# A change to a kernel

A Trainium2 kernel in raw Bass. Each change is traced through the code before it is run; then its result is given, and at the end why.

## The inputs

From the reference program:

~~~python
D_MODEL = 1024
BATCH = 1
SEQ = 1024
DEPTH = 1
DEC_BATCH = 8
DEC_SEQ = 16
PAST_LEN = 256
CHUNK = 64
EPS = 1e-6
SSM_HEADS = 32
SSM_HEADDIM = 64
D_INNER = SSM_HEADS * SSM_HEADDIM
D_STATE = 128
SSM_GROUPS = 8
HEADS_PER_GROUP = SSM_HEADS // SSM_GROUPS
CONV_W = 4
CONV_DIM = D_INNER + 2 * SSM_GROUPS * D_STATE
GROUP_NORM_DIM = D_INNER // SSM_GROUPS
N_HEADS = 16
N_KV = 4
HEAD_DIM = 64
Q_PER_KV = N_HEADS // N_KV
WINDOW = 128
WIN_CHUNKS = WINDOW // CHUNK
ATTN_DIM = N_HEADS * HEAD_DIM
KV_DIM = N_KV * HEAD_DIM
ATTN_SCALE = HEAD_DIM ** -0.5
PEER_HEADS = 8
N_KEYS = 128
N_EXPERTS = N_KEYS * N_KEYS
PEER_TOPK = 16
D_KEY = 256
D_HALF = D_KEY // 2
PEER_BLOCK = 256
OFF_XBC = D_INNER
OFF_DT = OFF_XBC + CONV_DIM
OFF_Q = OFF_DT + SSM_HEADS
OFF_K = OFF_Q + ATTN_DIM
OFF_V = OFF_K + KV_DIM
OFF_GATE = OFF_V + KV_DIM
IN_DIM = OFF_GATE + 2 * D_MODEL
kernel_name = "hybrid_ssd_swa_peer_stream_step"
~~~

The reference program's inputs, by name, type and shape:

~~~text
x_prompt: float32 [1, 1024, 1024]
x_sample: float32 [8, 16, 1024]
cache_attn_k: float32 [1, 8, 128, 4, 64]
cache_attn_v: float32 [1, 8, 128, 4, 64]
state_conv: float32 [1, 8, 3, 4096]
state_ssm: float32 [1, 8, 32, 64, 128]
c_prompt: float32 [1, 1024]
c_sample: float32 [8, 1024]
ada_w: float32 [1, 1024, 6144]
ada_b: float32 [1, 6144]
norm1_g: float32 [1, 1024]
w_in: float32 [1, 1024, 9760]
conv_w: float32 [1, 4, 4096]
conv_b: float32 [1, 4096]
dt_bias: float32 [1, 32]
a_log: float32 [1, 32]
d_skip: float32 [1, 32]
ssm_norm_g: float32 [1, 2048]
attn_sinks: float32 [1, 16]
w_branch_ssm: float32 [1, 2048, 1024]
w_branch_attn: float32 [1, 1024, 1024]
w_out: float32 [1, 1024, 1024]
norm2_g: float32 [1, 1024]
peer_wq: float32 [1, 1024, 2048]
peer_keys: float32 [1, 8, 2, 128, 128]
peer_u: float32 [1, 16384, 1024]
peer_v: float32 [1, 16384, 1024]
final_g: float32 [1024]
~~~

## The kernel

This version passes the check below. Parts that the changes do not touch are left out, as marked.

~~~python
import concourse.bass as bass
from concourse import mybir
from contextlib import ExitStack
P = 128
D = 1024
KD = D // P
SEQ = 1024
NB, TS = 8, 16
T = SEQ + NB * TS
NT = T // P
HALF = P // 2
NC_ = 1 + NB
# ... lines 13 to 15 left out
CW = T // 3
# ... lines 17 to 23 left out
H, HD, N = 32, 64, 128
G, R = 8, 4
INNER, CONV = H * HD, H * HD + 2 * G * N
TAPS = 4
NKV, QH, DH = 4, 4, 64
# ... lines 29 to 32 left out
MZ, MG, MQ, MK, MX = INNER // P, 2 * D // P, ATTN // P, KV // P, CONV // P
TZ, TG, TQ = 0, MZ, MZ + MG
# ... lines 35 to 43 left out
ds = bass.ds
START = 1
AHEAD = 1
C_ID, C_ONE, C_TRI, C_STRI, C_NEG, C_AM, C_IOTA, C_BM = 0, 128, 256, 512, 768, 1024, 1280, 1408
C_N = C_BM + NB
L_ID, L_ONE, L_IOTA, L_N = 0, P, 2 * P, 3 * P
class Steps:
    def __init__(self, eng, sem, per_turn=0, turn=0, before=0):
        self.eng, self.sem, self.per_turn, self.turn = eng, sem, per_turn, turn
        self.before = self.n = before
    def step(self, ins):
        ins.then_inc(self.sem, 1)
        self.n += 1
    def wait(self):
        self.eng.wait_ge(self.sem, self.turn * self.per_turn + self.n + START)
    def link(self, ins):
        self.step(ins)
        self.wait()
    def close(self):
        assert self.n - self.before == self.per_turn, (self.n - self.before, self.per_turn)
# ... lines 64 to 70 left out
    def sb(name, shape, dt=F32):
        return ctx.enter_context(nc.sbuf_tensor(name, shape, dt))
    def pb(name, shape):
        return ctx.enter_context(nc.psum_tensor(name, shape, F32))
    def sem(name, n=None, at=START):
        got = [nc.alloc_semaphore(name if n is None else f"{name}{i}") for i in range(n or 1)]
        held.extend(got)
        for s in got:
            if at:
                starter = (nc.gpsimd, nc.vector, nc.scalar, nc.sync)[s.num % 4]
                starter.sem_inc(s, at)
        return got[0] if n is None else got
# ... lines 83 to 90 left out
    for which, at in ((0, KD), (1, 4 * KD)):
# ... lines 92 to 103 left out
        sb, pb, sem = open_(nc, ctx)
        c, w = sb("cond", [P, KD, NC_]), sb("ada_ring", [P, 2, MB, KD, P])
        cs, bias, g1 = per["cond"], per["ada_b"], per["norm_g"]
        conds = sb("fr_conds", [NC_, M, P])
        x, out = sb("n1_x", [P, KD, T]), sb("n1_out", [P, 2, T])
        sq, total, rs = sb("n1_sq", [P, 2, T]), sb("n1_total", [P, T]), sb("n1_rs", [P, NT])
# ... lines 110 to 112 left out
        w_in, mm, copied, x_in = sem("fr_w_in", 2), sem("fr_mm", 2), sem("fr_copied", 2), sem("fr_x_in", KD)
        squared, added, summed, rooted, rec_r, spread_r = (sem("fr_" + n) for n in ("squared", "added", "summed", "rooted", "rec", "spread"))
        turned, mod_r, normed, moved, hi_r, lo_r, chain = (sem("fr_" + n) for n in ("turned", "mod", "normed", "moved", "hi", "lo", "chain"))
        first_in, first_hi, first_lo = sem("fr_first_in", 2), sem("fr_first_hi"), sem("fr_first_lo")
        block = begin(nc, ctx)
        ident, ones = per["const"][:, C_ID:C_ID + P], per["const"][:, C_ONE:C_ONE + P]
# ... lines 119 to 249 left out
SPLIT = ((0, 0), (0, 1), (1, 0))
# ... lines 251 to 258 left out
        last = product3_step(nc, ps, w, x, kt, k)
    return last
def phase_projection(nc, io, per, h, scr, vec, w, w2, ps):
# ... lines 262 to 267 left out
    with ExitStack() as ctx:
        sb, pb, sem = open_(nc, ctx)
# ... lines 270 to 296 left out
        w_in, mm = sem("pr_w_in", 2, at=START + 16), [sem("pr_mm0", at=START + 1), sem("pr_mm1")]
# ... lines 298 to 372 left out
                last = nc.tensor.transpose(pv[:, b, at:at + NC_], mod_rows[m % 2][:, m // 2], per["const"][0:NC_, C_ID:C_ID + NC_])
# ... lines 374 to 442 left out
        def _(dve):
# ... lines 444 to 482 left out
            def convolve(i, more):
                ch = Steps(dve, chains, 12, i, before=1)
                for s in range(2):
# ... lines 486 to 496 left out
                    for j in range(TAPS):
                        for _, src, dst in views:
                            if j == 0:
                                ins = nc.vector.tensor_scalar(dst(bufs[0]), src(0), cwt[:, s, 0:1], cwt[:, s, TAPS:TAPS + 1], ALU.mult, ALU.add)
                            else:
                                ins = nc.vector.scalar_tensor_tensor(out=dst(bufs[j]), in0=src(j), scalar=cwt[:, s, j:j + 1], in1=dst(bufs[j - 1]), op0=ALU.mult, op1=ALU.add)
# ... lines 503 to 510 left out
            with dve.Fori(0, XT - 1) as i:
                convolve(i, True)
            convolve(XT - 1, False)
            decays_to_end()
def ssd_groups(nc, io, per, scr, vec, h):
    LAST = NT - 1
    CH = 18
    W = R * HD
# ... lines 519 to 524 stand in the diff
        h0 = sb("sd_h0", [P, NB, W])
        hp = sb("sd_h", [P, W])
        vg = sb("sd_vec", [P, 2, 4, NT, R])
        skip, gain = sb("sd_skip", [P, G, 2]), sb("sd_gain", [P, G, 2])
        sg = sb("sd_skip_gain", [P, 2, 2, 2])
        y, rs = sb("sd_y", [P, 2, 2, T]), sb("sd_rs", [P, NT])
        sq = zT
# ... lines 532 to 538 stand in the diff
        psR = pb("sd_psR", [P, 2, 512])
        psF = pb("sd_psF", [P, 512])
        fw, fw2 = sb("sd_gate_w", [P, KD, P]), [sb("sd_gate_w_" + n, [P, 2, KD, P], F32R) for n in ("hi", "lo")]
        fo = sb("sd_gate_out", [P, 2, CW])
        fw_in, fw_hi, fw_lo = sem("sd_fw_in"), sem("sd_fw_hi", 2), sem("sd_fw_lo", 2)
        f_mm, f_out, f_st = sem("sd_f_mm"), sem("sd_f_out"), sem("sd_f_st", 2)
        x_in, z_in, h_in = sem("sd_in", 2), sem("sd_z_in"), sem("sd_h_in")
        small = sem("sd_small")
        vg_ready = sem("sd_vg", 2)
# ... lines 548 to 555 stand in the diff
        block = begin(nc, ctx)
# ... lines 557 to 616 stand in the diff
                pe.wait_ge(xdt_r[q], u + START)
                pe.wait_ge(bk_r[q], u + START)
                pe.wait_ge(mt_r[q], u + START)
                for j in range(2):
                    nc.tensor.transpose(psT[:, q, j * P:(j + 1) * P], xT[:, s, j, at], ident)
                nc.tensor.transpose(psT[:, q, 2 * P:3 * P], bT[:, s, at], ident)
                mm(psT[:, q, 3 * P:4 * P], bT[:, s, at], cT[:, s, at], start=True, stop=True).then_inc(tr[q], 1)
                pq, n = previous(i, s, c)
                pe.wait_ge(seg_r[pq], n + START)
                pe.wait_ge(ea_r[pq], n + START)
# ... lines 627 to 648 stand in the diff
                pe.wait_ge(y_read[q], u + START)
                pe.wait_ge(h_done[q], u + START)
                if c == LAST:
                    pe.wait_ge(h_in, i * 32 + (s + 1) * 16 + START)
                elif c > 0:
                    pq, n = previous(i, s, c)
                    pe.wait_ge(h_done[pq], n + START)
                for r in range(R):
                    o = psY[HD * (r % 2):HD * (r % 2) + HD, q, (r // 2) * P:(r // 2 + 1) * P]
                    if c == LAST:
                        for b in range(NB):
                            t = slice(b * TS, (b + 1) * TS)
                            mm(o[:, t], h0[:, b, r * HD:(r + 1) * HD], cts[:, q, r, t], start=(b == 0), stop=False, skip_group_check=True)
                    elif c > 0:
# ... lines 663 to 687 stand in the diff
                pe.wait_ge(rec_r, g + 1 + START)
                for n in range(first, end):
                    a, w = COLS[n]
                    if n >= 2:
                        pe.wait_ge(used_r, g * NV + n - 1 + START)
# ... lines 693 to 721 stand in the diff
                    act.wait_ge(f_mm, g * 2 * PIECES - (1 - j) * PIECES + START)
                nc.scalar.copy(fw2[0][:, j], fw[:]).then_inc(fw_hi[j], 1)
            def take_gates(i, s, n):
                g, b = i * 2 + s, n % 2
                act.wait_ge(f_mm, g * 2 * PIECES + n + 1 + START)
                act.wait_ge(f_st[b], (g * PIECES + n // 2) * 16 + START)
                nc.scalar.copy(fo[:, b], psF[:, 0:CW]).then_inc(f_out, 1)
                act.wait_ge(f_out, g * 2 * PIECES + n + 1 + START)
                m, at = n // PIECES, slice(n % PIECES * CW, (n % PIECES + 1) * CW)
                act.dma_start(scr["plain"][ds(g * 2 + (TG + m), 1), :, at].rearrange("m p t -> p (m t)"), fo[:, b]).then_inc(f_st[b], 16)
# ... lines 732 to 772 stand in the diff
            for s in range(2):
                act.wait_ge(y_st[s], G // 2 * 16 + START)
            act.wait_ge(hs_st, G * 16 + START)
            act.wait_ge(hp_st, G * 16 + START)
        @block.gpsimd
        def _(pool):
# ... lines 779 to 786 stand in the diff
                            pool.wait_ge(x_in[s], i * 64 + 64 + START)
                        nc.gpsimd.tensor_tensor(cts[:, q], cT[:, s, at].unsqueeze(1).to_broadcast([P, R, P]), ea[:, q], ALU.mult).then_inc(cts_r[q], 1)
# ... lines 789 to 796 stand in the diff
                v.reciprocal(rs[:], rs[:]).then_inc(rec_r, 1)
            def normalize(i, s, n):
                g = i * 2 + s
                a, w = COLS[n]
# ... lines 801 to 806 stand in the diff
                ins.then_inc(used_r, 1)
# ... lines 808 to 914 stand in the diff
def phase_attention(nc, io, per, scr):
    SCALE = DH ** -0.5
    LAST = NT - 1
    K2 = 2 * P
    with ExitStack() as ctx:
        sb, pb, sem = open_(nc, ctx)
        qT, kT = sb("at_qT", [DH, 2, QH, T]), sb("at_kT", [DH, 2, T])
# ... lines 922 to 932 left out
        psT = pb("at_psT", [P, 2, QH * P])
        psO = pb("at_psO", [P, 2, QH * P])
        small, qk_in, kv_in, qs_r = sem("at_small"), sem("at_qk_in", 2), sem("at_kv_in", 2), sem("at_qsr", 2)
        s_r, m_r, nm_r, es_r, p_r, pn_r, pt_r, ptc_r, o_r, oc_r = (
            sem("at_" + n, 2) for n in ("sr", "mr", "nmr", "esr", "pr", "pnr", "ptr", "ptcr", "or", "ocr"))
        chain, o_st, copied = sem("at_chain"), sem("at_ost", 2), sem("at_kout")
# ... lines 939 to 1105 left out
                    def normalize(c):
                        q, u = tile_(s, c)
                        u = i * NT + u
                        ks = columns(c)
                        n = ks.stop - ks.start
                        dve.wait_ge(p_r[q], u + 1 + START)
                        dve.wait_ge(es_r[q], u + 1 + START)
                        ch.link(vv.tensor_tensor(den[:, q], den[:, q], es[:, q], ALU.add))
                        ch.link(vv.reciprocal(den[:, q], den[:, q]))
                        vv.tensor_tensor(pr[:, q, :, ks], pr[:, q, :, ks], den[:, q].unsqueeze(2).to_broadcast([P, QH, n]), ALU.mult).then_inc(pn_r[q], 1)
# ... lines 1116 to 1130 left out
        sb, pb, sem = open_(nc, ctx)
# ... lines 1132 to 1136 left out
        x_in, x_hi, x_lo, m_hi, m_lo = sem("br_x_in", 2), sem("br_x_hi"), sem("br_x_lo"), sem("br_m_hi"), sem("br_m_lo")
        w_in, w_hi, w_lo, mm, ex_in, opened, scaled, done, stored, gate_r = (
            sem("br_" + n, 2) for n in ("w_in", "w_hi", "w_lo", "mm", "ex_in", "opened", "scaled", "done", "stored", "gate_r"))
        squared, added, summed, rooted = (sem("br_" + n) for n in ("squared", "added", "summed", "rooted"))
        block = begin(nc, ctx)
        ones = per["const"][:, C_ONE:C_ONE + P]
        sq, total = x_new[:, 0], x_new[:, 1]
# ... lines 1144 to 1146 left out
        plain = lambda array, m: array[ds(m, 1)].rearrange("m p t -> p (m t)")
# ... lines 1148 to 1251 left out
            def step(j, i, s, after):
                pe.wait_ge(w_lo[s], i + (j * HALF_T + 1) + START)
                pe.wait_ge(scaled[s], i + j * HALF_T + START)
                for k in range(KD):
                    if j < 3:
                        pe.wait_ge(x_lo, j * KD + k + 1 + START)
                    else:
                        pe.wait_ge(m_lo, k + 1 + START)
                    for a, b in SPLIT:
                        for c in range(3):
                            last = nc.tensor.matmul(ps[:, s, c, 0:CW], w[a][:, s, k], x[j % 2][b][:, k, c * CW:(c + 1) * CW],
                                                    start=(k == 0 and (a, b) == SPLIT[0]), stop=(k == KD - 1 and (a, b) == SPLIT[-1]))
                last.then_inc(mm[s], 1)
# ... lines 1265 to 1279 left out
            def add_squares(m):
                dve.wait_ge(squared, m + 1 + START)
                if m > 1:
                    dve.wait_ge(added, m - 1 + START)
                v.tensor_tensor(total, total, sq, ALU.add).then_inc(added, 1)
# ... lines 1285 to 1335 left out
def phase_peer(nc, io, per, scr):
    with ExitStack() as ctx:
        per = dict(per, late=ctx.enter_context(nc.sbuf_tensor("late_const", [P, L_N], F32)))
        hd = [ctx.enter_context(nc.sbuf_tensor("hd_" + n, [P, KD, TD], F32R)) for n in ("hi", "lo")]
        rows = ctx.enter_context(nc.sbuf_tensor("h_rows", [P, ST, D], F32))
        at = ctx.enter_context(nc.sbuf_tensor("picked_at", [P, ST, HK], U32))
# ... lines 1342 to 1354 left out
        sb, pb, sem = open_(nc, ctx)
        x, out = sb("n2_x", [P, KD, T]), sb("n2_out", [P, 2, T])
        rps, pst = pb("n2_rstd", [P, TB]), pb("n2_pst", [P, 2, ST, P])
        late_in, x_in = sem("n2_late_in"), sem("n2_x_in", KD)
        spread_r, normed, chain, moved, scaled, made, rest, turned, kept = (
            sem("n2_" + n) for n in ("spread", "normed", "chain", "moved", "scaled", "made", "rest", "turned", "kept"))
# ... lines 1361 to 1448 left out
        sb, pb, sem = open_(nc, ctx)
# ... lines 1450 to 1465 left out
        k_in, w_hi, w_lo, mm, q_r, sc_mm, sc_r, done = (sem("pk_" + n, HALVES) for n in ("kin", "whi", "wlo", "mm", "qr", "scmm", "scr", "done"))
        chain, e_in, e_out, out_r, w_in = (sem("pk_" + n) for n in ("chain", "ein", "eout", "outr", "win"))
        tr, copied, ru_out = sem("pk_tr", 2), sem("pk_copied", 2), sem("pk_ruout", 2)
# ... lines 1469 to 1472 left out
        def tile_of(n, s, k):
            return ((n - 1) * 2 + s) * TURNS + k, k % RING, ((n - 1) * 2 + s) * (TURNS // RING) + k // RING
# ... lines 1475 to 1702 left out
    S = 4
    US, UP = NBAT // S, NBAT // 2
    with ExitStack() as ctx:
        sb, pb, sem = open_(nc, ctx)
# ... lines 1707 to 1711 left out
        hot_r, weighed, weighed_too, mm = (sem("gt_" + n, S) for n in ("hot", "weighed", "weighed_too", "mm"))
# ... lines 1713 to 1805 left out
        sb, pb, sem = open_(nc, ctx)
        acc_g = sb("ex_acc_rows", [P, ST, D])
        x_first = u[:].rearrange("p e k c -> p (e k c)")[:, 0:T].unsqueeze(1)
        fg, x_in, early_r = sb("fo_g", [P, KD]), sem("fo_xin", KD), sem("ex_early")
# ... lines 1810 to 1839 left out
                def load_gate(g):
                    for e in range(E):
                        sp.wait_ge(gated[e], g * GB + START)
                    sp.dma_start(gate[:].rearrange("p h e t -> p (h e t)"), scr["gate"][:, ds(g, 1)].rearrange("p g h e t -> p (g h e t)")).then_inc(gate_in, 16)
# ... lines 1844 to 2113 left out
        sb, pb, sem = open_(nc, ctx)
        x_rest = sb("fo_x", [P, KD - AHEAD, T])
        x = [x_first[:, k] for k in range(AHEAD)] + [x_rest[:, k] for k in range(KD - AHEAD)]
        sq, y, rstd = sb("fo_sq", [P, 2, T]), sb("fo_y", [P, KD, T]), sb("fo_rstd", [P, T])
        late = sb("fo_late", [P, 2, P])
        ps, pst = pb("fo_ps", [P, TB]), pb("fo_pst", [P, 2, ST * P])
        x_r, y_st, y_r = sem("fo_xr"), sem("fo_yst"), sem("fo_yr")
        turned, scaled = sem("fo_turned"), sem("fo_scaled")
        squared, summed, rooted, rec_r = (sem("fo_" + n) for n in ("sq", "sum", "root", "rec"))
        block = begin(nc, ctx)
        ident, ones = per["late"][:, L_ID:L_ID + P], per["late"][:, L_ONE:L_ONE + P]
# ... lines 2125 to 2179 left out
    io = dict(io, **outs)
    with ExitStack() as ctx:
        sb, pb, sem = open_(nc, ctx)
        dram = lambda name, shape: nc.dram_tensor(name, shape, F32, kind="Internal").ap()
        scr = {
            "plain": dram("scr_plain", [NPLAIN, P, T]), "xbc": dram("scr_xbc", [MX, P, T]),
            "vd": dram("scr_vd", [P, NT, KV + H]), "ynorm": dram("scr_ynorm", [INNER // P, P, T]),
            "attn": dram("scr_attn", [ATTN // P, P, T]), "merged": dram("scr_merged", [KD, P, T]), "branch": dram("scr_branch", [KD, P, T]),
            "x1": dram("scr_x1", [KD, P, T]), "gate": dram("scr_gate", [P, N_KEYS // GE, TD // HALF, GE, HALF]), "u_rows": dram("scr_u_rows", [N_KEYS * P, D]),
        }
        per = {"mod": sb("mod", [P, 6 * KD, NC_]), "rs2": sb("rs2", [P, NT]),
               "gain": sb("gain", [P, 2, KD, NC_]), "eps": sb("eps", [P, 1]),
               "cond": sb("cond_silu", [P, KD, NC_]), "ada_b": sb("ada_bias", [P, 6 * KD]), "norm_g": sb("norm_gains", [P, 2, KD])}
        nc.vector.memset(per["eps"][:], EPS)
        with nc.sbuf_tensor("const", [P, C_N], F32) as const:
# ... lines 2195 to 2243 left out
        "w_main": tiles(np.concatenate([cols(0, INNER), cols(off_g, 2 * D), cols(off_q, ATTN), cols(off_k, KV), cols(off_xbc, CONV)], 1)),
# ... lines 2245 to 2267 left out
    feed, io = {}, {}
    for name, v in arrays.items():
        feed["in_" + name] = np.ascontiguousarray(v)
        io[name] = nc.dram_tensor("in_" + name, feed["in_" + name].shape, F32, kind="ExternalInput").ap()
# ... lines 2272 to 2287 left out
~~~

## The check

Each version is built for the chip and then run in the instruction-level simulator with its race detector on. The run must end, and the outputs must be finite and agree with the reference within bounds. A version can fail by a data race, a semaphore race, a deadlock, NaN or inf, wrong values, a read of memory that it has not written, or a refusal by the build. The simulator fills memory that was never written with NaN and refuses most reads of bytes that still belong to an earlier tile.

## Change 1, to the kernel above

~~~diff
--- before.py
+++ after.py
@@ -519,6 +519,7 @@
     FP = KD * len(SPLIT)
     PIECES = T // CW
     F = FP * PIECES
+    PAIRS = NB // 2
     with ExitStack() as ctx:
         sb, pb, sem = open_(nc, ctx)
         xT, bT, cT, zT = sb("sd_xT", [P, 2, 2, T]), sb("sd_bT", [P, 2, T]), sb("sd_cT", [P, 2, T]), sb("sd_zT", [P, 2, T])
@@ -532,7 +533,8 @@
         xdt, xe, bk = sb("sd_xdt", [P, 2, W]), sb("sd_xe", [P, 2, W]), sb("sd_bk", [P, 2, N])
         seg, ea, cts = (sb("sd_" + n, [P, 2, R, P]) for n in ("seg", "ea", "cts"))
         dec = mt = seg
-        xeb = sb("sd_xeb", [P, 2, W])
+        xe_own, bk_own, ea_own = sb("sd_xe_own", [P, W]), sb("sd_bk_own", [P, N]), sb("sd_ea_own", [P, NB, R])
+        bkb = sb("sd_bkb", [P, 2, 2, N])
         psT = pb("sd_psT", [P, 2, 512])
         psA = pb("sd_psA", [P, 512])
         psY = pb("sd_psY", [P, 2, 512])
@@ -548,8 +550,8 @@
         tr, cum = sem("sd_tr", 2), sem("sd_cum", 2)
         xdt_r, bk_r, seg_r, ea_r, dec_r, mt_r, cts_r = (sem("sd_" + n, 2) for n in ("xdtr", "bkr", "segr", "ear", "decr", "mtr", "ctsr"))
         y_r, s_r, y_read, h_done = (sem("sd_" + n, 2) for n in ("yr", "sr", "yread", "hdone"))
-        xeb_r, sb_r, sb_done = (sem("sd_" + n, 2) for n in ("xebr", "sbr", "sbdone"))
-        sq_r, var_r, root_r, rec_r, spread_r, used_r = (sem("sd_" + n) for n in ("sqr", "varr", "rootr", "recr", "spreadr", "usedr"))
+        bkb_r, state_mm, state_mul, state_r = (sem("sd_" + n) for n in ("bkbr", "statemm", "statemul", "stater"))
+        sq_r, sum_r, var_r, root_r, rec_r, spread_r, used_r = (sem("sd_" + n) for n in ("sqr", "sumr", "varr", "rootr", "recr", "spreadr", "usedr"))
         y_out, y_st, hs_st, hp_st = sem("sd_yout", 2), sem("sd_yst", 2), sem("sd_hsst"), sem("sd_hpst")
         yg_r = sem("sd_yg")
         chain = sem("sd_chain")
@@ -557,60 +559,66 @@
         ident, ones = per["const"][:, C_ID:C_ID + P], per["const"][:, C_ONE:C_ONE + P]
         tri = [per["const"][:, C_TRI + n * P:C_TRI + (n + 1) * P] for n in range(2)]
         neg = [per["const"][:, C_NEG + n * P:C_NEG + (n + 1) * P] for n in range(2)]
-        def chunk(s, c):
+        def chunk(i, s, c):
             k = s * NT + c
-            return k % 2, k // 2, int(c == LAST), slice(c * P, (c + 1) * P)
+            return k % 2, i * (CH // 2) + k // 2, int(c == LAST), slice(c * P, (c + 1) * P)
         def previous(i, s, c):
             k = s * NT + c - 1
             return k % 2, i * (CH // 2) + k // 2 + 1
-        SEMS_OF = (NB // 2, NB // 2 - 1)
-        def sample_states_done(eng, i, s):
-            q, u, _, _ = chunk(s, LAST)
-            for e in range(2):
-                eng.wait_ge(sb_done[e], (i * 2 + s + 1) * SEMS_OF[e] + START)
-            eng.wait_ge(h_done[q], i * (CH // 2) + u + 1 + START)
-        FINAL = (G // 2 - 1, 1)
+        OPENING, FINAL = (0, 0), (G // 2 - 1, 1)
         NV = len(COLS)
-        SPREAD = {3: (0, 2), 4: (2, NV)}
-        USED = {3: 0, 4: 1, 5: 2}
-        TAKEN = {4: 0, 7: 1}
-        IN_CHUNK = 8
-        IN_CHUNKS = IN_CHUNK * (LAST - 2)
-        IN_ROWS = (2 * F - IN_CHUNKS) // NB
+        GATES = {0: 0, 1: 1, 3: 2, 5: 3, 6: 4, 7: 5}
+        STATES = {1: (0,), 2: (1, 2), 3: (3,)}
+        MASKS = {0: (0, 1), 1: (2,), 2: (3,)}
+        VAR_AT, SPREAD, USED = 4, {5: (0, 2), 6: (2, NV)}, {5: (0, 1), 6: (2,)}
         def over_groups(eng, group):
-            group(0, 0, None)
-            group(0, 1, (0, 0))
-            with eng.Fori(1, G // 2) as i:
-                group(i, 0, (i - 1, 1))
-                group(i, 1, (i, 0))
+            group(0, 0, None, (0, 1))
+            group(0, 1, OPENING, (1, 0))
+            with eng.Fori(1, G // 2 - 1) as i:
+                group(i, 0, (i - 1, 1), (i, 1))
+                group(i, 1, (i, 0), (i + 1, 0))
+            group(G // 2 - 1, 0, (G // 2 - 2, 1), (G // 2 - 1, 1))
+            group(G // 2 - 1, 1, (G // 2 - 1, 0), None)
+        def after_step(i, s, c, nxt):
+            return (i, s, c + 1) if c < LAST else (nxt + (0,) if nxt else None)
         @block.sync
         def _(sp):
+            tile_of = lambda src, m: src[ds(m, 1)].rearrange("m p t -> p (m t)")
+            def load_x(i, s):
+                g = i * 2 + s
+                for j in range(2):
+                    sp.dma_start(xT[:, s, j], tile_of(scr["xbc"], g * 2 + j)).then_inc(x_in[s], 16)
+                sp.dma_start(bT[:, s], tile_of(scr["xbc"], g + INNER // P)).then_inc(x_in[s], 16)
+                sp.dma_start(cT[:, s], tile_of(scr["xbc"], g + (INNER // P + G))).then_inc(x_in[s], 16)
+            def load_gate(i, s, j):
+                sp.dma_start(fw[:], io["w_main"][ds((i * 2 + s) * 2 + (TG + j), 1)].rearrange("m p k c -> p (m k) c")).then_inc(fw_in, 16)
+            def group(i, s, before, nxt):
+                g = i * 2 + s
+                sp.wait_ge(fw_lo[0], g + 1 + START)
+                load_gate(i, s, 1)
+                if nxt:
+                    if before:
+                        sp.wait_ge(yg_r, g + START)
+                    load_x(*nxt)
+                    sp.wait_ge(fw_lo[1], g + 1 + START)
+                    load_gate(*nxt, 0)
+                if before:
+                    sp.wait_ge(var_r, g + START)
+                for j in range(2):
+                    sp.dma_start(zT[:, j], tile_of(scr["plain"], g * 2 + (TZ + j))).then_inc(z_in, 16)
+                if before:
+                    sp.wait_ge(hs_st, g * 16 + START)
+                sp.dma_start(h0[:], io["ssm_in"][ds(g, 1)].rearrange("g n b w -> n (g b) w")).then_inc(h_in, 16)
+            load_x(0, 0)
             sp.dma_start(skip[:], io["d_skip"][:]).then_inc(small, 16)
             sp.dma_start(gain[:], io["ssm_g"][:]).then_inc(small, 16)
-            with sp.Fori(0, G // 2) as i:
-                for s in range(2):
-                    g = i * 2 + s
-                    sp.wait_ge(y_out[s], i + START)
-                    tile_of = lambda src, m: src[ds(m, 1)].rearrange("m p t -> p (m t)")
-                    for j in range(2):
-                        sp.dma_start(xT[:, s, j], tile_of(scr["xbc"], g * 2 + j)).then_inc(x_in[s], 16)
-                    sp.dma_start(bT[:, s], tile_of(scr["xbc"], g + INNER // P)).then_inc(x_in[s], 16)
-                    sp.dma_start(cT[:, s], tile_of(scr["xbc"], g + (INNER // P + G))).then_inc(x_in[s], 16)
-                    sp.wait_ge(fw_lo[1], g + START)
-                    sp.dma_start(fw[:], io["w_main"][ds(g * 2 + TG, 1)].rearrange("m p k c -> p (m k) c")).then_inc(fw_in, 16)
-                    sp.wait_ge(hs_st, g * 16 + START)
-                    sp.dma_start(h0[:], io["ssm_in"][ds(g, 1)].rearrange("g n b w -> n (g b) w")).then_inc(h_in, 16)
-                    sp.wait_ge(fw_lo[0], g + 1 + START)
-                    sp.dma_start(fw[:], io["w_main"][ds(g * 2 + (TG + 1), 1)].rearrange("m p k c -> p (m k) c")).then_inc(fw_in, 16)
-                    sp.wait_ge(var_r, g + START)
-                    for j in range(2):
-                        sp.dma_start(zT[:, j], tile_of(scr["plain"], g * 2 + (TZ + j))).then_inc(z_in, 16)
+            load_gate(0, 0, 0)
+            over_groups(sp, group)
         @block.tensor
         def _(pe):
             mm = nc.tensor.matmul
             def prepare(i, s, c):
-                q, u, ms, at = chunk(s, c)
-                u = i * (CH // 2) + u
+                q, u, ms, at = chunk(i, s, c)
                 if c == 0:
                     pe.wait_ge(x_in[s], i * 64 + 64 + START)
                     pe.wait_ge(vg_ready[s], i + 1 + START)
@@ -627,22 +635,19 @@
                 for r in range(R):
                     last = mm(psA[:, r * P:(r + 1) * P], vg[:, s, 0, c, r:r + 1].to_broadcast([P, P]), tri[ms], start=True, stop=True)
                 last.then_inc(cum[q], 1)
-            def gates(i, s, first, end):
-                g = i * 2 + s
-                for f in range(first, end):
-                    n, p = f // FP, f % FP
-                    j, k, (a, b) = n // PIECES, p // len(SPLIT), SPLIT[p % len(SPLIT)]
-                    at = slice(n % PIECES * CW, (n % PIECES + 1) * CW)
-                    if f % F == 0:
-                        pe.wait_ge(fw_lo[j], g + 1 + START)
-                    if p == 0:
-                        pe.wait_ge(f_out, g * 2 * PIECES + n + START)
-                    last = mm(psF[:, 0:CW], fw2[a][:, j, k], h[b][:, k, at], start=(p == 0), stop=(p == FP - 1))
-                    if p == FP - 1:
-                        last.then_inc(f_mm, 1)
+            def gates(i, s, n):
+                g, j = i * 2 + s, n // PIECES
+                at = slice(n % PIECES * CW, (n % PIECES + 1) * CW)
+                if n % PIECES == 0:
+                    pe.wait_ge(fw_lo[j], g + 1 + START)
+                pe.wait_ge(f_out, g * 2 * PIECES + n + START)
+                for k in range(KD):
+                    for a, b in SPLIT:
+                        last = mm(psF[:, 0:CW], fw2[a][:, j, k], h[b][:, k, at],
+                                  start=(k == 0 and (a, b) == SPLIT[0]), stop=(k == KD - 1 and (a, b) == SPLIT[-1]))
+                last.then_inc(f_mm, 1)
             def scan(i, s, c):
-                q, u, ms, at = chunk(s, c)
-                u = i * (CH // 2) + u
+                q, u, ms, at = chunk(i, s, c)
                 pe.wait_ge(mt_r[q], u + 1 + START)
                 pe.wait_ge(xdt_r[q], u + 1 + START)
                 pe.wait_ge(cts_r[q], u + 1 + START)
@@ -663,25 +668,27 @@
                         mm(o, hp[:, r * HD:(r + 1) * HD], cts[:, q, r], start=True, stop=False)
                     last = mm(o, xdt[:, q, r * HD:(r + 1) * HD], mt[:, q, r], start=(c == 0), stop=True, skip_group_check=(c == LAST))
                 last.then_inc(y_r[q], 1)
-                pe.wait_ge(bk_r[q], u + 1 + START)
                 if c < LAST:
+                    pe.wait_ge(bk_r[q], u + 1 + START)
                     mm(psY[:, q, 256:512], bk[:, q], xe[:, q], start=True, stop=True).then_inc(s_r[q], 1)
-                    return
-                for b in range(NB):
-                    e, n = b % 2, b // 2
-                    pe.wait_ge(xeb_r[e], i * NB + s * (NB // 2) + n + 1 + START)
-                    if n == 0:
-                        pe.wait_ge(used_r, (i * 2 + s) * NV + START)
-                    pe.wait_ge(sb_done[e], (i * 2 + s) * SEMS_OF[e] + n + START)
-                    last = mm(psR[:, e, 0:W], bk[:, q], xeb[:, e], start=True, stop=True)
-                    last.then_inc(s_r[q] if b == NB - 1 else sb_r[e], 1)
-                    gates(i, s, IN_CHUNKS + b * IN_ROWS, IN_CHUNKS + (b + 1) * IN_ROWS if b < NB - 1 else 2 * F)
+                else:
+                    pe.sem_inc(s_r[q], 1)
+            def states(i, s, p):
+                g, n = i * 2 + s, (i * 2 + s) * PAIRS + p
+                pe.wait_ge(bkb_r, n + 1 + START)
+                if p < 2:
+                    pe.wait_ge(used_r, g * NV + START)
+                else:
+                    pe.wait_ge(state_r, n - 1 + START)
+                for e in range(2):
+                    last = mm(psR[:, p % 2, e * W:(e + 1) * W], bkb[:, p % 2, e], xe_own[:], start=True, stop=True)
+                last.then_inc(state_mm, 1)
             def variances(i, s):
-                pe.wait_ge(sq_r, i * 2 + s + 1 + START)
-                sample_states_done(pe, i, s)
+                g = i * 2 + s
+                pe.wait_ge(sum_r, g + 1 + START)
+                pe.wait_ge(state_r, (g + 1) * PAIRS + START)
                 for c in range(NT):
-                    for j in range(2):
-                        last = mm(psR[:, 0, c:c + 1], sq[:, j, c * P:(c + 1) * P], ones[:, 0:1], start=(j == 0), stop=(j == 1))
+                    last = mm(psR[:, 0, c:c + 1], sq[:, 0, c * P:(c + 1) * P], ones[:, 0:1], start=True, stop=True)
                 last.then_inc(var_r, 1)
             def spread(i, s, first, end):
                 g = i * 2 + s
@@ -693,29 +700,67 @@
                     for t in range(w // P):
                         last = mm(psR[:, n % 2, t * P:(t + 1) * P], rs[:, a // P + t:a // P + t + 1].to_broadcast([P, P]), ident, start=True, stop=True)
                     last.then_inc(spread_r, 1)
-            def group(i, s, before):
-                prepare(i, s, 0)
+            def group(i, s, before, nxt):
                 for c in range(NT):
-                    if c < LAST:
-                        prepare(i, s, c + 1)
-                        if 0 < c < LAST - 1:
-                            gates(i, s, (c - 1) * IN_CHUNK, c * IN_CHUNK)
+                    following = after_step(i, s, c, nxt)
+                    if following:
+                        prepare(*following)
+                    if before:
+                        for p in STATES.get(c, ()):
+                            states(*before, p)
+                        if c == VAR_AT:
+                            variances(*before)
+                        if c in SPREAD:
+                            spread(*before, *SPREAD[c])
+                    if c in GATES:
+                        gates(i, s, GATES[c])
                     scan(i, s, c)
-                    if before and c == 0:
-                        variances(*before)
-                    if before and c in SPREAD:
-                        spread(*before, *SPREAD[c])
+            prepare(0, 0, 0)
             over_groups(pe, group)
+            for p in range(PAIRS):
+                states(*FINAL, p)
             variances(*FINAL)
             spread(*FINAL, 0, NV)
         @block.scalar
         def _(act):
+            def decays(i, s, c):
+                q, u, ms, at = chunk(i, s, c)
+                act.wait_ge(tr[q], u + 1 + START)
+                act.wait_ge(s_r[q], u + START)
+                act.wait_ge(xdt_r[q], u + 1 + START)
+                nc.scalar.copy(bk_own[:] if c == LAST else bk[:, q], psT[:, q, 2 * P:3 * P]).then_inc(bk_r[q], 1)
+                act.wait_ge(cum[q], u + 1 + START)
+                act.wait_ge(cts_r[q], u + START)
+                act.wait_ge(h_done[q], u + START)
+                act.wait_ge(seg_r[q], u + 1 + START)
+                nc.scalar.activation(ea[:, q].rearrange("p r l -> p (r l)"), psA[:], ACT.Exp).then_inc(ea_r[q], 1)
+                act.wait_ge(mt_r[q], u + START)
+                for r in range(R):
+                    last = nc.scalar.activation(dec[:, q, r], seg[:, q, r], ACT.Exp, bias=vg[:, s, 1, c, r:r + 1])
+                last.then_inc(dec_r[q], 1)
+            def rows_of(i, s, p, first=False):
+                q, u, _, _ = chunk(i, s, LAST)
+                n = (i * 2 + s) * PAIRS + p
+                act.wait_ge(bk_r[q], u + 1 + START)
+                if p >= 2 or not first:
+                    act.wait_ge(state_mm, n - 1 + START)
+                for e in range(2):
+                    b = 2 * p + e
+                    last = nc.scalar.activation(bkb[:, p % 2, e], bk_own[:], ACT.Copy, scale=per["const"][:, C_BM + b:C_BM + b + 1])
+                last.then_inc(bkb_r, 1)
+            def squares(i, s):
+                act.wait_ge(yg_r, i * 2 + s + 1 + START)
+                nc.scalar.activation(sq[:], y[:, s], ACT.Square).then_inc(sq_r, 1)
+            def store_states(i, s):
+                g = i * 2 + s
+                act.wait_ge(state_r, (g + 1) * PAIRS + START)
+                act.dma_start(io["ssm_sample"][ds(g, 1)].rearrange("g n b w -> n (g b) w"), h0[:]).then_inc(hs_st, 16)
             def roots(i, s):
                 g = i * 2 + s
                 act.wait_ge(var_r, g + 1 + START)
                 act.wait_ge(spread_r, g * NV + START)
                 nc.scalar.activation(rs[:], psR[:, 0, 0:NT], ACT.Sqrt, bias=per["eps"][:, 0:1], scale=1.0 / W).then_inc(root_r, 1)
-            def round_gate_weights(i, s, j, first):
+            def round_gate_weights(i, s, j, first=False):
                 g = i * 2 + s
                 act.wait_ge(fw_in, g * 32 + j * 16 + 16 + START)
                 if not first:
@@ -732,41 +777,43 @@
             def store_y(i, s):
                 act.wait_ge(y_out[s], i + 1 + START)
                 act.dma_start(scr["ynorm"][ds((i * 2 + s) * 2, 2)].rearrange("m p t -> p m t"), y[:, s]).then_inc(y_st[s], 16)
-            def group(i, s, before):
-                round_gate_weights(i, s, 0, before is None)
+            def store_last_state(i, s):
+                q, u, _, _ = chunk(i, s, LAST - 1)
+                act.wait_ge(h_done[q], u + 1 + START)
+                act.dma_start(io["ssm_prompt"][ds(i * 2 + s, 1)].rearrange("g n w -> n (g w)"), hp[:]).then_inc(hp_st, 16)
+            def group(i, s, before, nxt):
                 for c in range(NT):
-                    q, u, ms, at = chunk(s, c)
-                    u = i * (CH // 2) + u
-                    act.wait_ge(tr[q], u + 1 + START)
-                    act.wait_ge(s_r[q], u + START)
-                    act.wait_ge(xdt_r[q], u + 1 + START)
-                    nc.scalar.copy(bk[:, q], psT[:, q, 2 * P:3 * P]).then_inc(bk_r[q], 1)
-                    act.wait_ge(cum[q], u + 1 + START)
-                    act.wait_ge(cts_r[q], u + START)
-                    act.wait_ge(h_done[q], u + START)
-                    act.wait_ge(seg_r[q], u + 1 + START)
-                    nc.scalar.activation(ea[:, q].rearrange("p r l -> p (r l)"), psA[:], ACT.Exp).then_inc(ea_r[q], 1)
-                    act.wait_ge(mt_r[q], u + START)
-                    for r in range(R):
-                        last = nc.scalar.activation(dec[:, q, r], seg[:, q, r], ACT.Exp, bias=vg[:, s, 1, c, r:r + 1])
-                    last.then_inc(dec_r[q], 1)
-                    if c == 2:
+                    following = after_step(i, s, c, nxt)
+                    if following:
+                        decays(*following)
+                    if before:
+                        for p in MASKS.get(c, ()):
+                            rows_of(*before, p, before is OPENING)
+                        if c == 0:
+                            squares(*before)
+                        if c == VAR_AT:
+                            roots(*before)
+                            store_states(*before)
+                        if c == 7:
+                            store_y(*before)
+                    if c == 1:
                         round_gate_weights(i, s, 1, before is None)
-                    if before and c == 2:
-                        roots(*before)
-                    if c in TAKEN:
-                        take_gates(i, s, TAKEN[c])
-                    if before and c == 7:
-                        store_y(*before)
-                for n in range(len(TAKEN), 2 * PIECES):
-                    take_gates(i, s, n)
-                act.wait_ge(yg_r, i * 2 + s + 1 + START)
-                nc.scalar.activation(sq[:], y[:, s], ACT.Square).then_inc(sq_r, 1)
-                sample_states_done(act, i, s)
-                act.dma_start(io["ssm_sample"][ds(i * 2 + s, 1)].rearrange("g n b w -> n (g b) w"), h0[:]).then_inc(hs_st, 16)
-                act.dma_start(io["ssm_prompt"][ds(i * 2 + s, 1)].rearrange("g n w -> n (g w)"), hp[:]).then_inc(hp_st, 16)
+                    if c == 6 and nxt:
+                        round_gate_weights(*nxt, 0)
+                    if c in GATES:
+                        take_gates(i, s, GATES[c])
+                    if c == LAST:
+                        store_last_state(i, s)
+            round_gate_weights(0, 0, 0, True)
+            decays(0, 0, 0)
             over_groups(act, group)
+            for p in range(2):
+                rows_of(*FINAL, p)
+            squares(*FINAL)
+            for p in range(2, PAIRS):
+                rows_of(*FINAL, p)
             roots(*FINAL)
+            store_states(*FINAL)
             store_y(*FINAL)
             for b in range(2):
                 act.wait_ge(f_st[b], G * PIECES * 16 + START)
@@ -779,8 +826,7 @@
             with pool.Fori(0, G // 2) as i:
                 for s in range(2):
                     for c in range(NT):
-                        q, u, ms, at = chunk(s, c)
-                        u = i * (CH // 2) + u
+                        q, u, ms, at = chunk(i, s, c)
                         pool.wait_ge(ea_r[q], u + 1 + START)
                         pool.wait_ge(y_r[q], u + START)
                         if c == 0:
@@ -789,8 +835,7 @@
         @block.vector
         def _(dve):
             v = nc.vector
-            PER = 2 * (2 + (LAST - 1) + NB)
-            dve.wait_ge(small, 32 + START)
+            PER = 2 * (2 + (LAST - 1))
             def reciprocals(i, s):
                 g = i * 2 + s
                 dve.wait_ge(root_r, g + 1 + START)
@@ -801,6 +846,7 @@
                 dve.wait_ge(spread_r, g * NV + n + 1 + START)
                 if n == 0:
                     dve.wait_ge(yg_r, g + 1 + START)
+                    dve.wait_ge(sq_r, g + 1 + START)
                 for j in range(2):
                     ins = v.scalar_tensor_tensor(out=y[:, s, j, a:a + w], in0=y[:, s, j, a:a + w], scalar=sg[:, s, 1, j:j + 1],
                                                  in1=psR[:, n % 2, 0:w], op0=ALU.mult, op1=ALU.mult)
@@ -808,107 +854,119 @@
                 if n == NV - 1:
                     dve.wait_ge(used_r, (g + 1) * NV + START)
                     dve.sem_inc(y_out[s], 1)
-            def rest_of_gate_weights(g, j):
-                dve.wait_ge(fw_hi[j], g + 1 + START)
+            def rest_of_gate_weights(i, s, j):
+                dve.wait_ge(fw_hi[j], i * 2 + s + 1 + START)
                 v.tensor_tensor(fw2[1][:, j], fw[:], fw2[0][:, j].bitcast(F32), ALU.subtract).then_inc(fw_lo[j], 1)
-            def group(ch, i, s, last):
+            def add_squares(i, s):
+                dve.wait_ge(sq_r, i * 2 + s + 1 + START)
+                v.tensor_tensor(sq[:, 0], sq[:, 0], sq[:, 1], ALU.add).then_inc(sum_r, 1)
+            def scalars_of(ch, i, s):
                 g = i * 2 + s
                 v.tensor_copy(vg[:, s].rearrange("p k t r -> p (k t r)"), vec[:, ds(g, 1)].rearrange("p g k t r -> p (g k t r)")).then_inc(vg_ready[s], 1)
-                ch.link(v.tensor_copy(sg[:, s, 0], skip[:, ds(g, 1)].rearrange("p g j -> p (g j)")))
+                ch.step(v.tensor_copy(sg[:, s, 0], skip[:, ds(g, 1)].rearrange("p g j -> p (g j)")))
                 ch.link(v.tensor_copy(sg[:, s, 1], gain[:, ds(g, 1)].rearrange("p g j -> p (g j)")))
                 dve.wait_ge(vg_ready[s], i + 1 + START)
-                dve.wait_ge(x_in[s], i * 64 + 64 + START)
-                dve.wait_ge(y_st[s], i * 16 + START)
-                def before(c):
-                    q, u, ms, at = chunk(s, c)
-                    u = i * (CH // 2) + u
-                    scaled = lambda out, kind: v.tensor_tensor(
-                        out[:, q].rearrange("p (r d) -> p r d", d=HD), psT[:, q, 0:W].rearrange("p (r d) -> p r d", d=HD),
-                        vg[:, s, kind, c].unsqueeze(2).to_broadcast([P, R, HD]), ALU.mult)
-                    dve.wait_ge(cum[q], u + 1 + START)
-                    dve.wait_ge(y_r[q], u + START)
-                    v.tensor_tensor(seg[:, q], psA[:].rearrange("p (r l) -> p r l", r=R),
-                                    neg[ms].unsqueeze(1).to_broadcast([P, R, P]), ALU.add).then_inc(seg_r[q], 1)
-                    dve.wait_ge(tr[q], u + 1 + START)
-                    dve.wait_ge(s_r[q], u + START)
-                    scaled(xdt, 2)
-                    scaled(xe, 3).then_inc(xdt_r[q], 1)
-                def masked(c):
-                    q, u, ms, at = chunk(s, c)
-                    u = i * (CH // 2) + u
-                    dve.wait_ge(dec_r[q], u + 1 + START)
-                    dve.wait_ge(bk_r[q], u + 1 + START)
-                    dve.wait_ge(y_r[q], u + START)
-                    v.tensor_tensor(mt[:, q], dec[:, q], psT[:, q, 3 * P:4 * P].unsqueeze(1).to_broadcast([P, R, P]), ALU.mult).then_inc(mt_r[q], 1)
-                def after(c):
-                    q, u, ms, at = chunk(s, c)
-                    u = i * (CH // 2) + u
-                    dve.wait_ge(y_r[q], u + 1 + START)
-                    if c < LAST:
-                        dve.wait_ge(s_r[q], u + 1 + START)
-                    for j in range(2):
-                        ins = v.scalar_tensor_tensor(out=y[:, s, j, at], in0=xT[:, s, j, at], scalar=sg[:, s, 0, j:j + 1],
-                                                     in1=psY[:, q, j * P:(j + 1) * P], op0=ALU.mult, op1=ALU.add)
-                    ins.then_inc(y_read[q], 1)
-                    if c == 0:
-                        dve.wait_ge(hp_st, g * 16 + START)
-                        v.tensor_copy(hp[:], psY[:, q, 256:512]).then_inc(h_done[q], 1)
-                    elif c < LAST:
-                        hv = hp[:].rearrange("p (r d) -> p r d", d=HD)
-                        pq, n = previous(i, s, c)
-                        dve.wait_ge(h_done[pq], n + START)
-                        ch.link(v.tensor_tensor(hv, hv, ea[:, q, :, P - 1:P].to_broadcast([P, R, HD]), ALU.mult))
-                        v.tensor_tensor(hp[:], hp[:], psY[:, q, 256:512], ALU.add).then_inc(h_done[q], 1)
-                    else:
-                        dve.wait_ge(xdt_r[q], u + 1 + START)
-                        dve.wait_ge(h_in, g * 16 + 16 + START)
-                        def rows_of(b):
-                            e, n = b % 2, b // 2
-                            dve.wait_ge(sb_r[e], g * SEMS_OF[e] + n + START)
-                            v.tensor_scalar(xeb[:, e], xe[:, q], per["const"][:, C_BM + b:C_BM + b + 1], None, ALU.mult).then_inc(xeb_r[e], 1)
-                        def update(b):
-                            e, n = b % 2, b // 2
-                            hv = h0[:, b].rearrange("p (r d) -> p r d", d=HD)
-                            ch.link(v.tensor_tensor(hv, hv, ea[:, q, :, b * TS + TS - 1:(b + 1) * TS].to_broadcast([P, R, HD]), ALU.mult))
-                            if b < NB - 1:
-                                dve.wait_ge(sb_r[e], g * SEMS_OF[e] + n + 1 + START)
-                            else:
-                                dve.wait_ge(s_r[q], u + 1 + START)
-                            v.tensor_tensor(h0[:, b], h0[:, b], psR[:, e, 0:W], ALU.add).then_inc(h_done[q] if b == NB - 1 else sb_done[e], 1)
-                        rows_of(0)
-                        for b in range(NB):
-                            if b < NB - 1:
-                                rows_of(b + 1)
-                            update(b)
-                before(0)
-                masked(0)
-                for c in range(NT):
-                    if c < LAST:
-                        before(c + 1)
-                    after(c)
-                    if c < LAST:
-                        masked(c + 1)
-                    if last and c == 2:
-                        reciprocals(*last)
-                    if last and c in USED:
-                        normalize(*last, USED[c])
-                    if c == 0:
-                        rest_of_gate_weights(g, 0)
-                    if c == 4:
-                        rest_of_gate_weights(g, 1)
-                q, u, _, _ = chunk(s, LAST)
-                dve.wait_ge(y_read[q], i * (CH // 2) + u + 1 + START)
+            def before_scan(i, s, c):
+                q, u, ms, at = chunk(i, s, c)
+                scaled = lambda out, kind: v.tensor_tensor(
+                    out.rearrange("p (r d) -> p r d", d=HD), psT[:, q, 0:W].rearrange("p (r d) -> p r d", d=HD),
+                    vg[:, s, kind, c].unsqueeze(2).to_broadcast([P, R, HD]), ALU.mult)
+                dve.wait_ge(cum[q], u + 1 + START)
+                dve.wait_ge(y_r[q], u + START)
+                v.tensor_tensor(seg[:, q], psA[:].rearrange("p (r l) -> p r l", r=R),
+                                neg[ms].unsqueeze(1).to_broadcast([P, R, P]), ALU.add).then_inc(seg_r[q], 1)
+                dve.wait_ge(tr[q], u + 1 + START)
+                dve.wait_ge(s_r[q], u + START)
+                if c == LAST:
+                    dve.wait_ge(state_mm, (i * 2 + s) * PAIRS + START)
+                scaled(xdt[:, q], 2)
+                scaled(xe_own[:] if c == LAST else xe[:, q], 3).then_inc(xdt_r[q], 1)
+            def masked(i, s, c):
+                q, u, ms, at = chunk(i, s, c)
+                dve.wait_ge(dec_r[q], u + 1 + START)
+                dve.wait_ge(bk_r[q], u + 1 + START)
+                dve.wait_ge(y_r[q], u + START)
+                v.tensor_tensor(mt[:, q], dec[:, q], psT[:, q, 3 * P:4 * P].unsqueeze(1).to_broadcast([P, R, P]), ALU.mult).then_inc(mt_r[q], 1)
+            def after_scan(ch, i, s, c):
+                q, u, ms, at = chunk(i, s, c)
+                g = i * 2 + s
+                dve.wait_ge(y_r[q], u + 1 + START)
+                if c < LAST:
+                    dve.wait_ge(s_r[q], u + 1 + START)
+                if c == 0:
+                    dve.wait_ge(x_in[s], i * 64 + 64 + START)
+                    dve.wait_ge(y_st[s], i * 16 + START)
+                for j in range(2):
+                    ins = v.scalar_tensor_tensor(out=y[:, s, j, at], in0=xT[:, s, j, at], scalar=sg[:, s, 0, j:j + 1],
+                                                 in1=psY[:, q, j * P:(j + 1) * P], op0=ALU.mult, op1=ALU.add)
+                ins.then_inc(y_read[q], 1)
+                if c == LAST:
+                    dve.wait_ge(ea_r[q], u + 1 + START)
+                    v.tensor_copy(ea_own[:].unsqueeze(3), ea[:, q].rearrange("p r (b t) -> p b r t", t=TS)[:, :, :, TS - 1:TS]).then_inc(h_done[q], 1)
+                    return
+                if c == 0:
+                    dve.wait_ge(hp_st, g * 16 + START)
+                    v.tensor_copy(hp[:], psY[:, q, 256:512]).then_inc(h_done[q], 1)
+                else:
+                    hv = hp[:].rearrange("p (r d) -> p r d", d=HD)
+                    pq, n = previous(i, s, c)
+                    dve.wait_ge(h_done[pq], n + START)
+                    ch.link(v.tensor_tensor(hv, hv, ea[:, q, :, P - 1:P].to_broadcast([P, R, HD]), ALU.mult))
+                    v.tensor_tensor(hp[:], hp[:], psY[:, q, 256:512], ALU.add).then_inc(h_done[q], 1)
+            def update_states(i, s, p):
+                g, n = i * 2 + s, (i * 2 + s) * PAIRS + p
+                q, u, _, _ = chunk(i, s, LAST)
+                if p == 0:
+                    dve.wait_ge(h_in, g * 16 + 16 + START)
+                    dve.wait_ge(h_done[q], u + 1 + START)
+                pair = h0[:, 2 * p:2 * p + 2]
+                hv = pair.rearrange("p b (r d) -> p b r d", d=HD)
+                v.tensor_tensor(hv, hv, ea_own[:, 2 * p:2 * p + 2].unsqueeze(3).to_broadcast([P, 2, R, HD]), ALU.mult).then_inc(state_mul, 1)
+                dve.wait_ge(state_mul, n + 1 + START)
+                dve.wait_ge(state_mm, n + 1 + START)
+                both = pair.rearrange("p b w -> p (b w)")
+                v.tensor_tensor(both, both, psR[:, p % 2], ALU.add).then_inc(state_r, 1)
+            def gated(i, s):
+                g = i * 2 + s
+                q, u, _, _ = chunk(i, s, LAST)
+                dve.wait_ge(y_read[q], u + 1 + START)
                 dve.wait_ge(z_in, g * 32 + 32 + START)
                 v.tensor_tensor(y[:, s], y[:, s], zT[:], ALU.mult).then_inc(yg_r, 1)
-            ch = Steps(dve, chain, PER, 0)
-            group(ch, 0, 0, None)
-            group(ch, 0, 1, (0, 0))
-            ch.close()
-            with dve.Fori(1, G // 2) as i:
-                ch = Steps(dve, chain, PER, i)
-                group(ch, i, 0, (i - 1, 1))
-                group(ch, i, 1, (i, 0))
-                ch.close()
+            def group(i, s, before, nxt):
+                ch = Steps(dve, chain, PER, i, before=2 + s * PER // 2)
+                for c in range(NT):
+                    following = after_step(i, s, c, nxt)
+                    if following:
+                        before_scan(*following)
+                    after_scan(ch, i, s, c)
+                    if following:
+                        masked(*following)
+                    if before:
+                        if c == 1:
+                            add_squares(*before)
+                        for p in STATES.get(c, ()):
+                            update_states(*before, p)
+                        if c == VAR_AT:
+                            reciprocals(*before)
+                        for n in USED.get(c, ()):
+                            normalize(*before, n)
+                    if c == 3:
+                        rest_of_gate_weights(i, s, 1)
+                    if c == 7 and nxt:
+                        rest_of_gate_weights(*nxt, 0)
+                        scalars_of(ch, *nxt)
+                    if c == LAST:
+                        gated(i, s)
+            dve.wait_ge(small, 32 + START)
+            scalars_of(Steps(dve, chain), 0, 0)
+            rest_of_gate_weights(0, 0, 0)
+            before_scan(0, 0, 0)
+            masked(0, 0, 0)
+            over_groups(dve, group)
+            for p in range(PAIRS):
+                update_states(*FINAL, p)
+                if p == 1:
+                    add_squares(*FINAL)
             reciprocals(*FINAL)
             for n in range(NV):
                 normalize(*FINAL, n)
~~~

### Trace

1. Hunks in order.
 - PAIRS = 4 is added.
 - `xeb` goes. `xe_own`, `bk_own`, `ea_own` and `bkb` arrive.
 - Semaphores `xeb_r, sb_r, sb_done` go. `bkb_r, state_mm, state_mul, state_r, sum_r` arrive.
 - `chunk` now takes i. New tables GATES, STATES, MASKS, VAR_AT, SPREAD and USED. `over_groups` passes `nxt` and peels both ends.
 - Sync loads x and the j=0 gate weights a group ahead, and the j=1 gate weights, z and h0 for the group itself.
 - PE: at most one gate piece per chunk, `states` in pairs into psR, `variances` on the summed square, and a bare `pe.sem_inc(s_r[q], 1)` at LAST.
 - ACT: `decays`, `rows_of`, `squares`, `store_states`, `store_last_state`.
 - Pool: `chunk` only.
 - DVE: split into before_scan, after_scan, masked, update_states, gated, add_squares.

2. Indices. NT = 9, LAST = 8 and CH = 18. For s=0, k is 0..8; for s=1, k is 9..17. Each parity has 9 uses per i, so u = 9i + k//2 is the prior count. `previous` at (i,0,0) gives k = -1, parity 1, count 9i, which is exactly the k=17 use of the turn before. The groups run 0, 1, then the loop over i=1,2, then 6 and 7: all eight.

3. The DVE chain. The prologue makes 2 steps. Group (0,0) starts at before=2, links c=1..7 up to 9, and `scalars_of` takes it to 11. Group (0,1) starts at 2+9 = 11, goes to 18, then 20. Group (1,0) waits from 18+2 = 20. At i=3 the base is 54+2. The counts agree, and one `link` after one `step` waits for both.

4. Gate weights. fw_in is 16 after the prologue, 32 after load_gate(0,0,1) and 48 after the next j=0, against waits g*32+j*16+16 of 16, 32 and 48. Each load follows the fw_lo of the one before, so a single transfer uses `fw`. Rounding (g+1, j=0) at c=6 waits f_mm ≥ 6g+3, pieces 0..2, and PE issued these by c=3. Rounding j=1 at c=1 waits 6g. PE piece 3 at c=5 wants fw_lo[1], which DVE gives at c=3. Piece 0 wants fw_lo[0], given by DVE at c=7 of the group before. psF alternates through f_out one piece at a time, and the f_st counts (3g+n//2)*16 match.

5. Can load_x overwrite live data? It fills slot 1-s, last used by group g-1, after `yg_r, g`. `gated` follows y_read of LAST, which follows y_r, which follows cts_r and PE's reads. VectorE is strict FIFO, so its earlier xT reads precede. The slot is free.

6. zT and sq share bytes. z load, then gated (yg_r), squares on ACT waiting yg_r, add_squares waiting sq_r, variances waiting sum_r, then the next z load waiting `var_r, g`. `normalize` changes y in place and now has `dve.wait_ge(sq_r, g + 1 + START)`, so Square reads the unscaled y.

7. The bare sem_inc. It is a sequencer instruction, so it is no completion signal under the Trainium skill's PSUM page. What relies on it? k=10 waits s_r[0] ≥ 5 before writing bk[0] and xdt[0]. The last matmul reading bk[0] and xe[0] is k=6; PE at k=8 waits h_done[0] ≥ 4, which DVE gave after s_r of k=6. LAST reads neither bk nor xe. Its xdt read is covered by DVE's y_r[0] ≥ 5 wait, which stands earlier in before_scan. The increments of s_r are ordered by the same h_done wait, so neither a data nor a semaphore race follows.

8. State pairs, g the earlier group. ACT masks p=0,1 at c=0, 2 at c=1 and 3 at c=2, waiting state_mm ≥ 4g+p-1, which frees bkb[p%2]; `before is OPENING` skips p<2 only for g=0. PE runs p=0 at c=1, 1 and 2 at c=2, 3 at c=3. p=2 needs state_r ≥ 4g+1 (DVE, c=1) and ACT's p=2; p=3 needs 4g+2 (DVE, c=2). ACT's p=3 waits for PE's p=1, which precedes scan(2). No cycle.

9. Operands of the pairs. xe_own: its write raises xdt_r, ACT's decays waits that, and bk_r and bkb_r follow, so PE sees it written. Its rewrite waits state_mm ≥ 4g. bk_own is written and read on ACT, in order, with the bk_r wait between for the read. ea_own is written under h_done and awaited at p=0. Its copy has [P,8,4,1] on both sides, the last token of each sample. The multiply has three free dims 2, 4, 64. Masking bk instead of xe gives the same product, since both scale the token partition. `ACT.Copy` with a [P,1] scale is a per-partition operand the engine takes. e=0 and e=1 fill the 256-column halves of one bank; the second start clears bits, not data, and neither half accumulates later.

10. psR banks. p<2 waits `used_r, g * NV`, so the earlier normalize reads are over. Variances waits state_r ≥ 4(g+1) before bank 0. roots reads after var_r. Spread waits rec_r, and n=2 waits used_r of n=0. DVE at p reads bank p%2, while PE writes the other until state_r. No two engines meet in a bank.

11. The variance chain. PE c=4 needs DVE's update 3 (c=3) and sum_r (c=1). roots on ACT at c=4, reciprocal on DVE at c=4, spread 0,1 at c=5, then 2 at c=6 after DVE's normalize at c=5. store_y is at c=7. COLS is left out; the old USED table implies NV = 3, which the new one covers.

12. h0 and hp. The h0 load for g waits hs_st ≥ 16g, set from ACT's c=4 store, before PE's LAST scan. The DVE update waits h_done of LAST, so after PE's h0 reads. hp is stored after h_done of c=7, and the c=0 copy waits hp_st ≥ 16g. ea[q] at k=10 waits cts_r and h_done, so the ea_own copy is done.

13. psT and psA across the group edge. prepare(next,0), k=9, waits xdt_r, bk_r and mt_r[1] ≥ 4, all given by k=7, then seg_r and ea_r of k=8. vg_ready comes from DVE at c=7, and vg's old readers ended with masked(LAST). sg's old reader, normalize at c=6, is followed by DVE's own wait on used_r before the rewrite.

14. Ends. FINAL: ACT rows 0,1, squares, rows 2,3; DVE updates 0,1, add_squares, 2,3; PE states 0..3. Each wait has its producer earlier. Final store waits count G*16 for hs and hp. Space grows by 3712-2048 = 1664 bytes; the total cannot be formed, since some lines are left out.

15. Weighing. No fault was found. The riskiest new access is the group k=10 write of bk[0] behind the bare sem_inc; PE's `pe.wait_ge(h_done[q], u + START)` closes it. What remains is the unseen space total and operand checks. The forecast is a pass.

Verdict before the run: it passes the check (chance of passing: 85 in 100).

### Result

The version passed the check. It also gave the right result on a Trainium2 chip.

## Why change 1 passed

A near version failed with a data race:

~~~text
PsumBankConflict: PSUM bank conflict (core 0): DVE READ(sd_psY) and the earlier PE WRITE(sd_psY) both use PSUM bank 3, partitions 0-31, and nothing orders them: the earlier instruction is PE instruction #4795 and engine DVE is only synchronized with PE instructions through #4794.
Prior Instruction I-2414 :  PE Matmult wait:S[sd_bkr0]>=2 out=[dt.float32@sd_psY_set+256:[[1024, 128], [1, 256]]] in=[dt.float32@sd_xe_set:[[512, 128], [1, 256]], dt.float32@sd_bk_set:[[256, 128], [1, 128]]] start_tensor_calc=True stop_tensor_calc=True tile_size=(128, 128) tile_position=(0, 0)  update:S[sd_sr0]++1
[cut]
~~~

From that version to this one:

~~~diff
--- before.py
+++ after.py
@@ -566,5 +566,5 @@
             k = s * NT + c - 1
             return k % 2, i * (CH // 2) + k // 2 + 1
-        FINAL = (G // 2 - 1, 1)
+        OPENING, FINAL = (0, 0), (G // 2 - 1, 1)
         NV = len(COLS)
         GATES = {0: 0, 1: 1, 3: 2, 5: 3, 6: 4, 7: 5}
@@ -574,5 +574,5 @@
         def over_groups(eng, group):
             group(0, 0, None, (0, 1))
-            group(0, 1, (0, 0), (1, 0))
+            group(0, 1, OPENING, (1, 0))
             with eng.Fori(1, G // 2 - 1) as i:
                 group(i, 0, (i - 1, 1), (i, 1))
@@ -739,9 +739,9 @@
                     last = nc.scalar.activation(dec[:, q, r], seg[:, q, r], ACT.Exp, bias=vg[:, s, 1, c, r:r + 1])
                 last.then_inc(dec_r[q], 1)
-            def rows_of(i, s, p):
+            def rows_of(i, s, p, first=False):
                 q, u, _, _ = chunk(i, s, LAST)
                 n = (i * 2 + s) * PAIRS + p
                 act.wait_ge(bk_r[q], u + 1 + START)
-                if n is not p or p >= 2:
+                if p >= 2 or not first:
                     act.wait_ge(state_mm, n - 1 + START)
                 for e in range(2):
@@ -789,5 +789,5 @@
                     if before:
                         for p in MASKS.get(c, ()):
-                            rows_of(*before, p)
+                            rows_of(*before, p, before is OPENING)
                         if c == 0:
                             squares(*before)
@@ -892,4 +892,6 @@
                 g = i * 2 + s
                 dve.wait_ge(y_r[q], u + 1 + START)
+                if c < LAST:
+                    dve.wait_ge(s_r[q], u + 1 + START)
                 if c == 0:
                     dve.wait_ge(x_in[s], i * 64 + 64 + START)
@@ -903,5 +905,4 @@
                     v.tensor_copy(ea_own[:].unsqueeze(3), ea[:, q].rearrange("p r (b t) -> p b r t", t=TS)[:, :, :, TS - 1:TS]).then_inc(h_done[q], 1)
                     return
-                dve.wait_ge(s_r[q], u + 1 + START)
                 if c == 0:
                     dve.wait_ge(hp_st, g * 16 + START)
~~~

The easiest place to break is `psY[:, q]`. The y matmuls fill columns 0 to 255, and the state matmul writes `psY[:, q, 256:512]` in the same bank. `y_r[q]` is raised before that matmul, so a DVE read of the y half that waits only for `y_r` can meet PE in the bank, although the columns differ. In `after_scan`, `if c < LAST:` with `dve.wait_ge(s_r[q], u + 1 + START)` comes before both y reads and closes this.

The near version waited for `s_r` only after those reads. Its message names the PE write at `sd_psY_set+256`, which waits for `sd_bkr0` >= 2 and raises `sd_sr0`. That is the state matmul at u = 0, since u + 1 + START = 2. DVE was synchronized through #4794, likely the matmul that raises `y_r`, and the write is #4795. The DVE reader is likely the first `scalar_tensor_tensor`.

The kernel before the change had the same early wait. At LAST no state matmul writes psY, so `y_r` suffices there.

The rule comes from the message and the Trainium skill's PSUM page: two engines must be kept apart by bank and quadrant, not by address. The page records the collision as a hardware error with bad data. The near version on a chip: not run.

The trace in hindsight. The forecast was right, but no step decided the real risk. Step 7 asked what relies on `s_r` and followed only the `bk`, `xe` and `xdt` buffers. Step 10 covered only the psR banks. The psY bank, shared by the y reads and the state matmul, was never checked, and step 15 named another access as the riskiest. The recounts hold: chain values 9, 11, 18 and 20, the `state_r` thresholds, and 3712 - 2048 = 1664 bytes. The result settles the space and operand doubts left in steps 14 and 15. Step 11 inferred NV = 3 from the old `USED` table, because the `COLS` line is left out.

To carry over. When waits are regrouped around a PSUM tile whose halves hold two matmul results in one bank, check that every read of either half is ordered against every matmul into that bank and quadrant, not only against the one that wrote its columns.
